# A change to a kernel

A Trainium2 kernel in raw Bass. Each change is traced through the code before it is run; then its result is given, and at the end why.

## The inputs

From the reference program:

~~~python
D_MODEL = 1024
BATCH = 1
SEQ = 512
DEPTH = 1
N_META = 16
POOL_WIDTH = D_MODEL // 2
POOL_WINDOWS = (2, 4, 8, 16)
POOL_GROUP = POOL_WIDTH // len(POOL_WINDOWS)
N_HEADS = 8
HEAD_DIM = 64
ATTN_WIDTH = N_HEADS * HEAD_DIM
Q_BLOCK = 128
RMS_EPS = 1e-6
IN_SIZES = (POOL_WIDTH, POOL_WIDTH, ATTN_WIDTH, ATTN_WIDTH, ATTN_WIDTH, ATTN_WIDTH, N_HEADS, D_MODEL, D_MODEL)
N_IN = 2 * POOL_WIDTH + 4 * ATTN_WIDTH + N_HEADS + 2 * D_MODEL
N_HEADS_2 = D_MODEL // HEAD_DIM
N_SB_HEADS = N_HEADS_2 // 2
N_CA_HEADS = N_HEADS_2 - N_SB_HEADS
D_SB = N_SB_HEADS * HEAD_DIM
D_CA = N_CA_HEADS * HEAD_DIM
D_IN = 3 * D_SB + 3 * D_CA
D_FF = 4 * D_MODEL
CHUNK = 64
LEFT_CHUNKS = 8
BAND = (LEFT_CHUNKS + 1) * CHUNK
REL_CLIP = 128
N_REL = 2 * REL_CLIP + 1
EPS = 1e-6
NEG_INF = -1e30
_drawn_inputs = setup_inputs
def setup_inputs(seed=0):
    out = dict(first_inputs(seed))
    for name, value in second_inputs(seed + 1).items():
        if name != "x":
            out[name + "_2"] = value
    return out
def setup_inputs(seed=0):
    import zlib
    import numpy as np
    out = dict(_drawn_inputs(seed))
    spreads = {}
    factors = {'meta_tokens': 3.465,
     'norm_g': 6.23,
     'final_norm_g': 2.872,
     'g_norm1_2': 8.0,
     'g_q_2': 8.0,
     'g_k_2': 8.0,
     'rel_bias_2': 8.0,
     'g_norm2_2': 8.0,
     'b_ada_2': 3.408}
    for name, (base, spread) in spreads.items():
        noise = np.random.default_rng([zlib.crc32(name.encode()), seed]).standard_normal(out[name].shape)
        drawn = base * np.exp(spread * noise) if base else spread * noise
        out[name] = __import__('jax').numpy.asarray(drawn.astype(out[name].dtype))
    for name, factor in factors.items():
        out[name] = (out[name] * factor).astype(out[name].dtype)
    return out
~~~

## The kernel

This version passes the check below. Parts that the changes do not touch are left out, as marked.

~~~python
from contextlib import ExitStack
import concourse.bass as bass
from concourse import mybir
F32 = mybir.dt.float32
F32R = mybir.dt.float32r
ALU = mybir.AluOpType
ACT = mybir.ActivationFunctionType
AX = mybir.AxisListType
D = 1024
SEQ = 512
META = 16
TOK = META + SEQ
# ... lines 13 to 28 left out
        for kh in range(2):
# ... lines 30 to 37 left out
        for kh in (1, 0):
# ... lines 39 to 46 left out
FG, CA, SB = range(8), range(8, 16), range(16, 24)
LAST_J = {h: -1 if h in FG else 0 for h in range(24)}
def n_score(h, i):
    return 4 * h + 4 - i
# ... lines 51 to 66 left out
AGE = dict(logits=1, max=2, exp=3, rcp=4, norm=5, sig=1, scan=3, weight=4, ph=1, pl=2, half=1, both=2, oh=3, ol=4,
# ... lines 68 to 72 left out
        for _ in range(n):
# ... lines 74 to 76 left out
def program(nc, x, xcols, wall, wf, poolw, params, fng, wada, crow_in, rel, out):
# ... lines 78 to 84 left out
    W_VCA, W_CA, W_VSB, W_SB, W_O, W_MLP = 28, 30, 34, 36, 40, 44
# ... lines 86 to 95 left out
    before = {W_OUT + 3: ("up", 16), W_VCA: ("up", 16), W_VCA + 1: over[W_OUT + 1], W_CA: over[W_OUT + 2],
              W_CA + 1: over[W_VCA + 1], W_MLP: ("value", n_turn(23, 0)), W_MLP + 2: over[W_O + 2]}
    for w_ in range(NH, NW):
        before.setdefault(w_, over[w_ - NH])
    with ExitStack() as ctx:
        def sb(name, shape, dt=F32, where=ctx):
            return where.enter_context(nc.sbuf_tensor(name, shape, dt))
        psum = ctx.enter_context(nc.psum_tensor("psum", [128, 8, 512], F32))
        bank = [psum[:, i, :] for i in range(8)]
# ... lines 105 to 129 left out
        mod = sb("mod", [128, 48])
# ... lines 131 to 134 left out
        c_ng, c_ps, c_g1, c_g2, c_gqk, c_bf, c_bada = (prm[:, 0:8], prm[:, 8:12], prm[:, 12:20], prm[:, 20:28],
# ... lines 136 to 163 left out
        x1 = sb("x1", [128, 4, D], where=w1)
# ... lines 165 to 167 left out
        ml = sb("ml", [128, 8, SEQ], F32R, where=w1a)
# ... lines 169 to 174 left out
        qk = sb("qk", [128, 2, 2, SEQ], where=b2a)
# ... lines 176 to 187 left out
        sq = two
        w2 = ExitStack()
        x2 = sb("x1b", [128, 4, D], where=w2)
        xn2 = sb("xnb", [128, 2, D], where=w2)
# ... lines 192 to 197 left out
        d = sems("dma_", "q0", "q1", "w0", "w1", "w2", "small", "wf", "pw", "c", "cb0", "cb1", "wa0", "wa1", "wa2", "wa3",
                 "crow",
                 "x0", "x1", "x2", "x3", "gf", "g0", "g1", "gt0", "gt1", "x4", "x5", "x6", "x7", "bt0", "bt1", "kd0", "kd1", "out")
        t = sems("pe_", "half", "ss0", "rb", "zh", "v", "f", "tpc", "za", "qz", "ku", "y", "g", "up", "out", "tp1",
                 "vca", "pq", "ss", "vsb", "o", "tp2", "w1", "w2", "score", "turn", "value")
        a = sems("act_", "wh", "sq0", "hh0", "rb", "hn", "wfh", "v", "f", "crow", "za", "qh", "kh", "z", "u", "zs", "yh", "g", "mh",
# ... lines 204 to 210 stand in the diff
            if w in (W_OUT + 3, W_VCA):
                i = 4 * (w - W_OUT - 3)
                return tuple(y[:, i:i + 4, :].rearrange("p a b -> p (a b)") for y in (ah, al))
            if w == W_MLP:
                return wx[:, 0, :], wx[:, 1, :]
            return wh[:, w % NH, :], wl[:, w % NH, :]
# ... lines 217 to 219 left out
        f_qk = {p: m for m, (kind, p) in enumerate(ORDER_1) if kind == "qk"}
        beats_f, first_f = beats_of(pieces_of(FG), [0] * 16 + [1] * 112 + [1, 2] * 16,
                                    lambda x: 0 if x is None else 16 * (f_qk[x[1] // 2] + 1) + 7)
        steps_s = 188
        beats_s, first_s = beats_of(
            pieces_of(CA) + pieces_of(SB), [1, 1, 1, 1, 2] * 22 + [1, 1] + [1, 2] * 24 + [2] * 7 + [4] * 5 + [1] * 16,
# ... lines 226 to 228 left out
        for x_ in beats_f + beats_s:
            if x_ and x_[0] == "T":
                n_ = n_turn(x_[1], x_[2])
                bk_ = (3, 6)[n_ % 2]
                turn_bank[n_] = (bk_, had[bk_])
                had[bk_] = n_
# ... lines 235 to 248 left out
        def off(h, i):
            m = META if h in FG else 0
            return sum(m + 128 * (j + 1) for j in range(i))
        PT = {0: 0, 1: 512, 2: 896, 3: 1152, -1: 1280}
        def head(h):
            if h in FG:
# ... lines 255 to 257 left out
        def block_p(h, i):
            m = META if h in FG else 0
            o = off(h, i)
            return head(h)[0][:, o:o + m + 128 * (i + 1)]
        def score_bank(h, i):
            return (4, 5, 4)[i] if h in FG else (5, 4, 5, 4)[i]
        def scores_at(h, i):
            m, n = META if h in FG else 0, 128 * (i + 1)
# ... lines 266 to 268 left out
        def small(h, i):
            c = 56 + 4 * (n_score(h, i) % 16)
            return sm[:, c:c + 1], sm[:, c + 1:c + 2], sm[:, c + 2:c + 3]
        def n_sb(h, i):
            return n_score(h, i) - 64
# ... lines 274 to 278 left out
            uppers[w_], lowers[w_] = {0: (0,), 1: (1,), 2: (2,), 3: (3,)}, {1: (0,), 2: (1,), 4: (2,), 5: (3,)}
        uppers[W_VSB + 1], lowers[W_VSB + 1] = {4: (0,), 5: (1,), 6: (2,), 7: (3,)}, {5: (0,), 6: (1,), 7: (2, 3)}
        uppers[W_O + 1], lowers[W_O + 1] = {3: (0,), 4: (1,), 5: (2,), 6: (3,)}, {4: (0,), 5: (1,), 6: (2,), 7: (3,)}
        def upper_at(w, s_):
            return uppers.get(w, UPPER).get(s_, ()) if w + 1 < NW else ()
        def lower_at(w, s_):
# ... lines 285 to 291 stand in the diff
                for part_ in range(2):
                    n_ = 16 * p_ + 8 * sub_ + part_
# ... lines 294 to 300 stand in the diff
                return n - 184, 2
            m = (n - 160) % 12
            i, kt = (m // 4, 4 + m % 4) if m < 8 else ((m - 8) // 2, (m - 8) % 2)
            return 2 * ((n - 160) // 12) + i, kt
        def out_bank(h):
            return bank[2 if h in SB and h % 2 else 7]
# ... lines 307 to 329 left out
        def _(e):
# ... lines 331 to 344 left out
            def row_of_c(h):
                if h > 1:
                    e.wait_ge(v["score"], n_score(h - 2, 0))
                e.dma_start(cb[:, h % 2, :], crows[h:h + 1, :].to_broadcast([128, TOK])).then_inc(d[f"cb{h % 2}"], 16)
            def twice(p):
                _, _, *keys = stacks(p)
                for i, k in enumerate(keys):
                    if i < 2:
                        e.wait_ge(a["kh"], 2 * p + i + 1)
                    else:
                        e.wait_ge(v["kl"], 2 * p + i - 1)
# ... lines 356 to 371 left out
            for i in range(4):
                e.dma_start(x1[:, i, :], x[128 * i:128 * i + 128, :]).then_inc(d[f"x{i}"], 16)
            e.dma_start(gf[:, :], fng.to_broadcast([128, D])).then_inc(d["gf"], 16)
            loads_to(W_OUT + 3 + NR)
            for i in range(4):
                e.wait_ge(a["xk"], i + 1)
                e.dma_start(kept[i], x1[:, i, :]).then_inc(d[f"x{4 + i}"], 16)
            def table(h):
                if h > 9:
                    e.wait_ge(v["score"], n_score(h - 2, 0))
# ... lines 382 to 398 left out
            for i in range(4):
                e.wait_ge(d[f"x{4 + i}"], 32)
                e.dma_start(x2[:, i, :], kept[i]).then_inc(d[f"x{i}"], 16)
            loads_to(len(units))
        @block.scalar
        def _(e):
# ... lines 405 to 417 left out
            def first_unit(c, n, done):
                part = slice(512 * c, 512 * (c + n))
                e.dma_start(raw[:, 0, part], wall[0][:, part]).then_inc(d[done], 16)
            def h_raw(kt):
                e.wait_ge(d[f"x{kt}"], 16)
                if kt == 0:
                    e.wait_ge(d["small"], 16)
                e.activation(hh[:, kt, 0:TOK], xt[:, kt, :], ACT.Copy, scale=c_ng[:, kt:kt + 1]).then_inc(a["hh0"], 1)
# ... lines 426 to 429 left out
            def h_first(kt):
# ... lines 431 to 435 left out
                e.activation(hh[:, kt, 0:TOK], xt[:, kt, :], ACT.Copy, scale=c_ng[:, kt:kt + 1]).then_inc(a["hn"], 1)
            def values(i):
# ... lines 438 to 441 left out
                e.activation(v2[0:r, i, :, 0:64], bank[i if i < 4 else 7][0:r, :].rearrange("p (h c) -> p h c", h=8),
                             ACT.Copy, scale=sm[0:r, 48 + i:49 + i]).then_inc(a["v"], 1)
            e.dma_start(prm[:, :], params).then_inc(d["small"], 16)
# ... lines 445 to 481 left out
            e.activation(fe[:, :], fe[:, :], ACT.Exp, scale=-1.0).then_inc(a["f"], 1)
            e.wait_ge(a["f"], 2)
            e.activation(fe[:, :], fe[:, :], ACT.Ln, bias=1.0).then_inc(a["f"], 1)
# ... lines 485 to 498 left out
            def queries(p, src, scale, parts=(0, 1)):
                upper = stacks(p)
                if p > 1 and 0 in parts:
                    e.wait_ge(t["score"], 8 * p - 8)
                for i in parts:
                    e.activation(upper[i][64 * i:64 * i + 64, :], src[64 * i:64 * i + 64, :], ACT.Copy,
                                 scale=scale).then_inc(a["qh"], 1)
            def keys(p, src, parts=(0, 1)):
                _, _, *upper = stacks(p)
                for i in parts:
                    dst = upper[i][64 * i:64 * i + 64, :]
                    if p < 4:
                        dst = dst.rearrange("p (a b) -> p a b", a=2)
# ... lines 512 to 519 stand in the diff
                e.activation(block_p(h, i), block_p(h, i), ACT.Copy, scale=mx).then_inc(a["norm"], 1)
            def sigmoids(h, i):
                n = 128 * (i + 1)
                gg = gb[n_score(h, i) % 2]
                e.wait_ge(t["score"], n_score(h, i))
                e.wait_ge(t["turn"], n_turn(h - 2, 0))
                e.activation(block_p(h, i), scores_at(h, i), ACT.Sigmoid).then_inc(a["sig"], 1)
# ... lines 527 to 530 left out
                e.activation(gg[:, 512 - n:512], scores_at(h, i), ACT.Sigmoid, scale=-1.0).then_inc(a["sig1"], 1)
            def turned(h, j):
                _, ph, _, _, _ = head(h)
                rows, w_ = (128 if j >= 0 else META), 512 - 128 * max(j, 0)
                bk, _ = turn_bank[n_turn(h, j)]
                e.wait_ge(t["turn"], n_turn(h, j))
                if h == 8:
                    e.wait_ge(v["xn1"], 4)
                elif h > 0:
# ... lines 540 to 546 left out
            def out_upper(h):
                y = head(h)[4]
                if h in FG:
                    e.wait_ge(v["oz"], h // 2 + 1)
                else:
                    e.wait_ge(v["o"], h + 1)
                    e.wait_ge(t["vca"], 4)
                e.activation(ah[:, y, :], tmp[:, 1, :], ACT.Copy).then_inc(a["oh"], 1)
            def beat(flat, b_):
                def at(age):
                    return flat[b_ - age] if b_ >= age else None
                if (x_ := at(AGE["norm"])) and x_[0] == "S" and x_[1] not in SB:
                    normalize(*x_[1:])
                if ends(x_ := at(AGE["oh_fg"])) and x_[1] in FG and x_[1] % 2:
                    out_upper(x_[1])
                if ends(x_ := at(AGE["oh"])) and x_[1] not in FG and x_[1] % 2:
                    out_upper(x_[1])
                if (x_ := at(AGE["exp"])) and x_[0] == "S" and x_[1] not in SB:
                    exp(*x_[1:])
                if (x_ := at(AGE["sig"])) and x_[0] == "S" and x_[1] in SB:
                    sigmoids(*x_[1:])
                if (x_ := at(AGE["ph"])) and x_[0] == "T":
                    turned(*x_[1:])
                if ends(x_ := at(AGE["half"])):
                    half_out(x_[1])
            def pool_gate(p, part):
                if part == 0:
                    e.wait_ge(v["y"], p + 1)
                    e.activation(z_raw[p], z_raw[p], ACT.Sigmoid).then_inc(a["zs"], 1)
                else:
                    e.wait_ge(v["yz"], p + 1)
                    e.wait_ge(t["score"], n_score(7, 0))
# ... lines 579 to 648 left out
            def squares(i, part):
                n = 2 * i + part
                if part == 0:
                    e.wait_ge(v["x1"], 4 + i + 1)
                else:
                    e.wait_ge(v["yk"], i + 1)
                e.wait_ge(a["n1"], n) if n else e.wait_ge(v["tile"], 40)
                e.activation(products, scaled[:, i % 2, :] if part else x1[:, i, :], ACT.Square, scale=1.0 / 32,
                             accum_out=sm[:, 120 + n:121 + n]).then_inc(a["n1"], 1)
            def keep(i):
                e.wait_ge(g["rs1"], 3 * i + 3)
                e.activation(x1[:, i, :], scaled[:, i % 2, :], ACT.Copy, scale=sm[:, 128 + 2 * i:129 + 2 * i]).then_inc(a["xk"], 1)
            def h_upper(i, b):
                e.wait_ge(v["t1"], 2 * i + b + 1)
# ... lines 663 to 666 left out
            def vca(i):
                e.wait_ge(t["vca"], i + 1)
                e.activation(v_ca[:, i, :, 0:64], bank[VCA_BANK[i]].rearrange("p (h c) -> p h c", h=8),
                             ACT.Copy).then_inc(a["vca"], 1)
# ... lines 671 to 693 left out
            vca(0)
# ... lines 695 to 697 left out
            vca(1)
            h_upper(3, 0)
            h_upper(3, 1)
            upper(W_CA, 2)
            vca(2)
            upper(W_CA, 3)
            vca(3)
            e.preload_act_table_set("natural_log_exp_and_others")
# ... lines 706 to 722 stand in the diff
                        e.wait_ge(v["qn"], 2 * p - 7)
# ... lines 724 to 730 stand in the diff
                for b_ in range(first_s[n], first_s[n + 1]):
                    beat(beats_s, b_)
                if n < 64 and k % 8 == 7:
# ... lines 734 to 740 stand in the diff
                elif n in VSB_OUT:
                    i = VSB_OUT.index(n)
                    e.wait_ge(t["vsb"], i + 1)
                    if i == 0:
                        e.wait_ge(v["kl"], 16)
                    e.activation(v_sb[:, i, :, 0:64], bank[VSB_BANK[i]].rearrange("p (h c) -> p h c", h=8),
                                 ACT.Copy).then_inc(a["vsb"], 1)
                if 96 <= n < 176 and n - 96 in SB_UPPER:
                    for p, sub, part in SB_UPPER[n - 96]:
                        e.wait_ge(t["pq"], 8 + 2 * p + sub + 1)
                        if sub:
                            keys(8 + p, bank[0], (part,))
                        else:
                            if p == 1:
                                e.wait_ge(t["value"], n_turn(15, 0))
                            queries(8 + p, bank[1], 0.125, (part,))
            for b_ in range(first_s[steps_s], end_s):
                beat(beats_s, b_)
            def squares_2(ch, i):
                n = 4 * ch + i
                e.wait_ge(v["x2"], 2 * n + 2)
                e.wait_ge(a["n3"], n) if n else e.wait_ge(t["value"], n_turn(23, 0))
                e.activation(junk_2, x2[:, i, 512 * ch:512 * ch + 512], ACT.Square, scale=1.0 / 32,
                             accum_out=sm[:, 136 + n:137 + n]).then_inc(a["n3"], 1)
            def h_upper_2(i, b):
                e.wait_ge(v["t2"], 2 * i + b + 1)
# ... lines 767 to 794 left out
            def relu_sq(n):
# ... lines 796 to 798 left out
                else:
                    e.wait_ge(v["hl2"], 8)
# ... lines 801 to 806 left out
            for q in range(4):
# ... lines 808 to 821 left out
                for m in range(4):
                    w = W_MLP + 8 * q + 4 + m
                    for s_ in range(8):
                        slot(w, s_)
                        if q == 3 and m % 2 and s_ % 2:
                            ch, i = m // 2, s_ // 2
                            e.wait_ge(v["x3"], 2 * (24 + 4 * ch + i) + 2)
                            e.dma_start(out[128 * i:128 * i + 128, 512 * ch:512 * ch + 512],
                                        x2[:, i, 512 * ch:512 * ch + 512]).then_inc(d["out"], 16)
            e.wait_ge(d["out"], 16 * 8)
        @block.vector
        def _(e):
# ... lines 834 to 838 left out
            def sum_up(m):
# ... lines 840 to 842 left out
                if m == 40:
                    e.wait_ge(t["score"], n_score(23, 0))
                e.tensor_tensor_reduce(out=products, in0=src, in1=crow, scale=1.0, scalar=0.0, op0=ALU.mult,
                                       op1=ALU.add, accum_out=sm[:, m:m + 1]).then_inc(v["tile"], 1)
                if m in (23, 39, 47):
                    lo = {23: 0, 39: 24, 47: 40}[m]
                    e.wait_ge(v["tile"], m + 1)
                    e.tensor_tensor(mod[:, lo:m + 1], sm[:, lo:m + 1], c_bada[:, lo:m + 1], ALU.add).then_inc(v["mod"], 1)
                if m in (23, 39):
                    s_ = m // 24
                    e.wait_ge(v["mod"], s_ + 1)
                    e.scalar_tensor_tensor(cols[:, s_, :], mod[:, 24 * s_ + 8:24 * s_ + 16], 1.0, (c_g1, c_g2)[s_],
                                           ALU.add, ALU.mult).then_inc(v["ada"], 1)
# ... lines 856 to 860 left out
            def h_lower_raw(kt):
                e.wait_ge(a["hh0"], kt + 1)
                e.scalar_tensor_tensor(hl[:, kt, 0:TOK], xt[:, kt, :], c_ng[:, kt:kt + 1], hh[:, kt, 0:TOK].bitcast(F32),
                                       ALU.mult, ALU.subtract).then_inc(v["hl0"], 1)
            def normed_first(kt):
                e.wait_ge(a["rb"], 1)
                e.tensor_tensor(xt[:, kt, :], xt[:, kt, :], rs[:, :], ALU.mult).then_inc(v["xn0"], 1)
            def h_lower_first(kt):
                e.wait_ge(a["hn"], kt + 1)
                e.scalar_tensor_tensor(hl[:, kt, 0:TOK], xt[:, kt, :], c_ng[:, kt:kt + 1], hh[:, kt, 0:TOK].bitcast(F32),
                                       ALU.mult, ALU.subtract).then_inc(v["hn"], 1)
# ... lines 872 to 878 left out
            def add_squares(kt):
# ... lines 880 to 882 left out
                e.tensor_tensor(acc[:, :], sqs[:, 0, :] if kt == 1 else acc[:, :], sqs[:, kt % 2, :],
                                ALU.add).then_inc(v["acc"], 1)
# ... lines 885 to 902 left out
            e.tensor_scalar(sm[0:META, 52:53], bank[4][0:META, 8:9], 1.0 / D, EPS, ALU.mult,
                            ALU.add).then_inc(v["ss0"], 1)
            e.wait_ge(g["rs0"], 2)
            for i in range(4):
                e.tensor_scalar(dg[:, i, :], ident[:, :], sm[:, 48 + i:49 + i], None, ALU.mult).then_inc(v["dg"], 1)
            e.tensor_scalar(dg[0:META, 4, 0:META], ident[0:META, 0:META], sm[0:META, 52:53], None,
                            ALU.mult).then_inc(v["dg"], 1)
# ... lines 910 to 918 left out
            e.tensor_tensor(fa[:, 0:META], bank[6][:, 0:META], rs[:, 0:META], ALU.mult).then_inc(v["f"], 1)
            e.tensor_tensor(fa[:, META:TOK], bank[5], rs[:, META:TOK], ALU.mult).then_inc(v["f"], 1)
            e.wait_ge(v["f"], 2)
            e.tensor_scalar(fa[:, :], fa[:, :], c_bf, None, ALU.add).then_inc(v["f"], 1)
# ... lines 923 to 927 left out
            e.tensor_tensor_scan(fc[:, :], ones[:, 0:1].to_broadcast([128, TOK]), fa[:, :], 0.0, ALU.mult, ALU.add).then_inc(v["scan"], 1)
            def gate(n):
                e.wait_ge(t["za"], n + 1)
                e.tensor_tensor(za[:, n, :], bank[n % 2], rs[:, META:TOK], ALU.mult).then_inc(v["za"], 1)
            def silu(n):
                e.wait_ge(a["za"], n + 1)
                e.tensor_tensor(za[:, n, :], tmp[:, n % 2, :], za[:, n, :], ALU.mult).then_inc(v["za"], 1)
# ... lines 935 to 956 left out
            def queries(p, src, scale, parts=(0, 1)):
                both = stacks(p)
                for i in parts:
                    rows, other = slice(64 * i, 64 * i + 64), slice(64 - 64 * i, 128 - 64 * i)
                    e.wait_ge(a["qh"], 2 * p + i + 1)
                    e.scalar_tensor_tensor(both[i][other, :], src[rows, :], scale, both[i][rows, :].bitcast(F32),
                                           ALU.mult, ALU.subtract).then_inc(v["ql"], 1)
            def keys(p, src, parts=(0, 1)):
                _, _, *both = stacks(p)
                for i in parts:
                    rows = slice(64 * i, 64 * i + 64)
                    dst, upper_ = both[2 + i][rows, :], both[i][rows, :].bitcast(F32)
                    if p < 4:
                        dst, upper_ = (x_.rearrange("p (a b) -> p a b", a=2) for x_ in (dst, upper_))
                    e.wait_ge(a["kh"], 2 * p + i + 1)
# ... lines 972 to 978 stand in the diff
                        e.wait_ge(d[f"cb{h % 2}"], 16 * (h // 2 + 1))
                        if h > 1:
                            e.wait_ge(t["turn"], n_turn(h - 2, -1))
                        elif h == 0:
                            e.wait_ge(v["cc"], 1)
                            e.wait_ge(t["f"], 2)
                    e.scalar_tensor_tensor(block_p(h, i), scores_at(h, i), ccol[:, i, h:h + 1],
                                           cb[:, h % 2, 0:META + n], ALU.add, ALU.subtract).then_inc(v["score"], 1)
                else:
                    if i == 3:
                        e.wait_ge(g["bt"], h - 7)
# ... lines 990 to 1005 stand in the diff
                e.reciprocal(mx, su).then_inc(v["rcp"], 1)
            def sticks(h, i):
                n = 128 * (i + 1)
                gg = gb[n_score(h, i) % 2][:, 512 - n:512]
                e.wait_ge(g["mask1"], 2 * n_sb(h, i))
                e.tensor_tensor_scan(gg[:, ::-1], gg[:, ::-1], ones[:, 0:1].to_broadcast([128, n]), 1.0, ALU.mult,
                                     ALU.mult).then_inc(v["scan_s"], 1)
            def stick_weights(h, i):
# ... lines 1014 to 1017 left out
                e.tensor_tensor(block_p(h, i), block_p(h, i), gb[n_score(h, i) % 2][:, 513 - n:513],
                                ALU.mult).then_inc(v["pw"], 1)
            def turned(h, j):
                _, ph, pl, _, _ = head(h)
                rows, w_ = (128 if j >= 0 else META), 512 - 128 * max(j, 0)
                bk, _ = turn_bank[n_turn(h, j)]
# ... lines 1024 to 1027 left out
            def both_out(h):
# ... lines 1029 to 1032 left out
                e.tensor_tensor(tmp[par:par + 64, 1, :], out_bank(h)[0:64, :], tmp[0:64, 0, :],
                                ALU.add).then_inc(v["o"], 1)
            def out_gate(h):
                e.wait_ge(v["o"], h + 1)
                e.tensor_tensor(tmp[:, 1, :], tmp[:, 1, :], za[:, h // 2, :], ALU.mult).then_inc(v["oz"], 1)
# ... lines 1038 to 1042 left out
            def beat(flat, b_):
                def at(age):
                    return flat[b_ - age] if b_ >= age else None
                if ends(x_ := at(AGE["ol_fg"])) and x_[1] in FG and x_[1] % 2:
                    out_lower(x_[1])
                if ends(x_ := at(AGE["ol"])) and x_[1] not in FG and x_[1] % 2:
                    out_lower(x_[1])
                if (x_ := at(AGE["weight"])) and x_[0] == "S" and x_[1] in SB:
                    stick_weights(*x_[1:])
                if (x_ := at(AGE["rcp"])) and x_[0] == "S" and x_[1] not in SB:
                    inverse_sum(*x_[1:])
                if (x_ := at(AGE["scan"])) and x_[0] == "S" and x_[1] in SB:
# ... lines 1055 to 1061 stand in the diff
                if ends(x_ := at(AGE["both"])):
                    both_out(x_[1])
                if (x_ := at(AGE["logits"])) and x_[0] == "S" and x_[1] not in SB:
                    logits(*x_[1:])
            def pool_sums(p, s_):
                n = p * (p + 3) // 2
                dd, lo = 1 << s_, (1 << (s_ + 1)) - 1
# ... lines 1069 to 1075 left out
                if s_ <= p:
                    e.tensor_tensor(us[s_ % 2][:, lo:TOK], src[:, lo:TOK], src[:, lo - dd:TOK - dd],
                                    ALU.add).then_inc(v["u"], 1)
                else:
                    e.scalar_tensor_tensor(us[(p + 1) % 2][:, META:TOK], us[p % 2][:, META:TOK], 1.0 / (2 << p),
                                           ub[:, META:TOK], ALU.mult, ALU.subtract).then_inc(v["u"], 1)
            def pool_out(p):
                e.wait_ge(t["y"], p + 1)
                e.scalar_tensor_tensor(y_raw[p], bank[2 if p == 3 else 0], c_ps[:, p:p + 1], z_raw[p], ALU.mult,
                                       ALU.mult).then_inc(v["y"], 1)
            def pool_gate(p, part):
                if part == 0:
                    e.wait_ge(a["zs"], p + 1)
                    e.tensor_tensor(y_raw[p], y_raw[p], z_raw[p], ALU.mult).then_inc(v["yz"], 1)
# ... lines 1090 to 1092 left out
            for n in range(steps_f):
# ... lines 1094 to 1096 left out
                if k == 9 and n < 128 and ORDER_1[n // 16][0] == "qk":
                    queries(ORDER_1[n // 16][1], bank[0], 0.125)
                if k == 1 and 16 <= n < 144 and ORDER_1[n // 16 - 1][0] == "qk":
# ... lines 1100 to 1116 left out
            e.tensor_tensor(crow, crow, products, ALU.mult).then_inc(v["crow"], 1)
            def merge(ee, i):
# ... lines 1119 to 1121 left out
                if i % 2 == 0:
                    if n:
                        e.wait_ge(a["mh"], n)
                        e.wait_ge(v["ml"], n)
                    else:
                        e.wait_ge(v["yl"], 4)
                e.tensor_tensor(two[:, i % 2, :], bank[up_bank(ee, i)], sg[:, i, :], ALU.mult).then_inc(v["m"], 1)
                if i % 2:
                    e.wait_ge(v["m"], 3 * n + 2)
                    e.tensor_tensor(two[:, 0, :], two[:, 0, :], two[:, 1, :], ALU.add).then_inc(v["m"], 1)
            def merge_lower(n):
                e.wait_ge(a["mh"], n + 1)
                e.tensor_tensor(ml[:, n, :], two[:, 0, :], mh[:, n, :].bitcast(F32), ALU.subtract).then_inc(v["ml"], 1)
# ... lines 1135 to 1148 left out
            def residual_1(ch, i):
# ... lines 1150 to 1153 left out
                e.tensor_tensor(o, bank[OUT_BANK[ch][i]], o, ALU.add).then_inc(v["x1"], 1)
# ... lines 1155 to 1162 left out
            def scale(i):
                if i > 1:
                    e.wait_ge(a["xk"], i - 1)
                    e.wait_ge(v["xn1"], i - 1)
# ... lines 1167 to 1169 left out
                e.wait_ge(v["x1"], 4 + i + 1)
                e.tensor_tensor(scaled[:, i % 2, :], x1[:, i, :], gf[:, :], ALU.mult).then_inc(v["yk"], 1)
            def norms(i):
                e.wait_ge(g["rs1"], 3 * i + 3)
                e.wait_ge(t["tp1"], i) if i else e.wait_ge(v["ol"], 4)
                e.tensor_scalar(normed, scaled[:, i % 2, :], sm[:, 129 + 2 * i:130 + 2 * i], None,
                                ALU.mult).then_inc(v["xn1"], 1)
            def h_mod(i, b):
                e.wait_ge(t["tp1"], i + 1)
                if i:
                    e.wait_ge(v["hl1"], 2 * i + b - 1)
                elif b == 0:
                    e.wait_ge(v["ada"], 1)
                    e.wait_ge(v["ml"], 8)
                for k in range(4):
                    kt = 4 * b + k
                    ins = e.tensor_scalar(two[:, b, 128 * k:128 * k + 128], bank[TURN_BANK[i % 2][b]][:, 128 * k:128 * k + 128],
                                          cols[:, 0, kt:kt + 1], mod[:, kt:kt + 1], ALU.mult, ALU.add)
                ins.then_inc(v["t1"], 1)
            def h_lower(i, b):
                e.wait_ge(a["hh1"], 2 * i + b + 1)
                part = (slice(None), slice(4 * b, 4 * b + 4), slice(META + 128 * i, META + 128 * i + 128))
                e.tensor_tensor(hl[part], two[:, b, :].rearrange("p (k c) -> p k c", k=4), hh[part].bitcast(F32),
                                ALU.subtract).then_inc(v["hl1"], 1)
            def vca(i):
                e.wait_ge(a["vca"], i + 1)
                e.tensor_tensor(v_ca[:, i, :, 64:128], bank[VCA_BANK[i]].rearrange("p (h c) -> p h c", h=8),
                                v_ca[:, i, :, 0:64].bitcast(F32), ALU.subtract).then_inc(v["vca"], 1)
# ... lines 1198 to 1200 left out
            scale(0)
# ... lines 1202 to 1205 left out
            scale(1)
# ... lines 1207 to 1209 left out
            scale(2)
# ... lines 1211 to 1216 left out
            scale(3)
# ... lines 1218 to 1224 left out
            vca(0)
# ... lines 1226 to 1230 left out
            vca(1)
# ... lines 1232 to 1234 left out
            h_lower(3, 1)
            lower(W_CA, 2)
            vca(2)
            lower(W_CA, 3)
            vca(3)
            for n in range(steps_s):
# ... lines 1241 to 1256 stand in the diff
                    if sub:
                        keys(8 + p, bank[0], (part,))
                    else:
# ... lines 1260 to 1277 stand in the diff
                                    v_sb[:, i, :, 0:64].bitcast(F32), ALU.subtract).then_inc(v["vsb"], 1)
            for b_ in range(first_s[steps_s], end_s):
                beat(beats_s, b_)
            def add_gated(j, bk, ready, n, ch, i, sem):
                o = x2[:, i, 512 * ch:512 * ch + 512]
                dst = tmp[:, n % 2, :]
# ... lines 1284 to 1287 left out
                elif n == 0:
# ... lines 1289 to 1293 left out
                e.tensor_tensor(dst, bank[bk], gt[:, j, 512 * ch:512 * ch + 512], ALU.mult).then_inc(sem, 1)
                e.wait_ge(sem, 2 * n + 1)
                e.tensor_tensor(o, o, dst, ALU.add).then_inc(sem, 1)
            def norm_2(i):
# ... lines 1298 to 1300 left out
                e.tensor_scalar(xn2[:, i % 2, :], x2[:, i, :], sm[:, 144 + i:145 + i], None,
                                ALU.mult).then_inc(v["xn2"], 1)
            def h_mod_2(i, b):
                e.wait_ge(t["tp2"], i + 1)
                if i:
                    e.wait_ge(v["hl2"], 2 * i + b - 1)
                elif b == 0:
                    e.wait_ge(v["ada"], 2)
                    e.wait_ge(v["qn"], 8)
                for k in range(4):
                    kt = 4 * b + k
                    ins = e.tensor_scalar(two[:, b, 128 * k:128 * k + 128],
                                          bank[TURN_BANK_2[i % 2][b]][:, 128 * k:128 * k + 128],
                                          cols[:, 1, kt:kt + 1], mod[:, 24 + kt:25 + kt], ALU.mult, ALU.add)
                ins.then_inc(v["t2"], 1)
            def h_lower_2(i, b):
                e.wait_ge(a["hh2"], 2 * i + b + 1)
                part = (slice(None), slice(4 * b, 4 * b + 4), slice(META + 128 * i, META + 128 * i + 128))
                e.tensor_tensor(hl[part], two[:, b, :].rearrange("p (k c) -> p k c", k=4), hh[part].bitcast(F32),
                                ALU.subtract).then_inc(v["hl2"], 1)
            def out_sum(ch, i):
                add_gated(0, W_O_BANK[ch][i], t["o"], 4 * ch + i, ch, i, v["x2"])
# ... lines 1323 to 1362 left out
            def square(n):
# ... lines 1364 to 1366 left out
                else:
                    e.wait_ge(v["score"], 64)
                e.scalar_tensor_tensor(s2[n % 2], bank[w1_bank(n)], 0.0, two[:, n % 2, :], ALU.max,
                                       ALU.mult).then_inc(v["r2"], 1)
# ... lines 1371 to 1397 left out
        def _(e):
# ... lines 1399 to 1413 left out
            def mask_fg(h, i):
                p = block_p(h, i)
                n = p.shape[1]
                e.wait_ge(v["score"], n_score(h, i))
                e.affine_select(out=p[:, n - 128:n], in_=p[:, n - 128:n], compare_op=ALU.is_ge, fill=NEG, base=0,
                                pattern=[[-1, 128]], channel_multiplier=1).then_inc(g["mask"], 1)
# ... lines 1420 to 1428 left out
            def gate_rows(s_):
                e.wait_ge(v["mod"], 2 * s_ + 1)
# ... lines 1431 to 1447 left out
            def load_tile(m):
                if m in range(4, 40) or m > 43:
                    e.wait_ge(v["tile"], m - 3)
                dst, loaded, _ = tile_of(m)
# ... lines 1452 to 1454 left out
            for i in range(4):
# ... lines 1456 to 1458 left out
                e.tensor_scalar(r[:, 0:1], m1, EPS, None, ALU.add).then_inc(g["rs1"], 1)
                e.wait_ge(a["n1"], 2 * i + 2)
                e.wait_ge(g["rs1"], 3 * i + 1)
                e.tensor_scalar(r[:, 1:2], r[:, 0:1], EPS, m2, ALU.mult, ALU.add).then_inc(g["rs1"], 1)
# ... lines 1463 to 1489 left out
        def _(e):
# ... lines 1491 to 1576 left out
            def score(h, i):
# ... lines 1578 to 1606 left out
            def turn(h, j):
# ... lines 1608 to 1612 left out
                else:
                    e.wait_ge(a["norm"], n_score(h, i0))
# ... lines 1615 to 1618 left out
                if h == 8 and j == 3:
                    e.wait_ge(v["vca"], 4)
# ... lines 1621 to 1625 left out
            def value(h, j):
                _, ph, pl, vals, _ = head(h)
                i0, rows, w_ = max(j, 0), (128 if j >= 0 else META), 512 - 128 * max(j, 0)
                lhs = vals[0:rows, j if j >= 0 else 4, :]
                if j == 3:
                    if h == 0:
                        e.wait_ge(v["v"], 5)
                    elif h == 8:
                        e.wait_ge(v["vca"], 4)
                    elif h == 16:
                        e.wait_ge(v["vsb"], 4)
                    if h == 17:
                        e.wait_ge(v["vsb"], 3)
# ... lines 1639 to 1650 left out
            def product(p):
# ... lines 1652 to 1656 left out
                else:
                    m = [kind for kind in ORDER_1].index(("uz", p)) + 1
                    e.wait_ge(*((a["z"], ORDER_1[m][1] + 1) if ORDER_1[m][0] == "uz" else (v["ql"], 2 * ORDER_1[m][1] + 2)))
                e.matmul(bank[2 if p == 3 else 0], pw[:, 128 * p:128 * p + 128], us[(p + 1) % 2][:, META:TOK],
                         start=True, stop=True).then_inc(t["y"], 1)
            for m in range(8):
                w = W_1 + m
                for k in range(16):
                    n = 16 * m + k
                    if k == 0:
# ... lines 1667 to 1671 left out
                        else:
                            e.wait_ge(v["ql"], 2 * ORDER_1[m - 1][1] + 2)
                        if m > 1 and ORDER_1[m - 2][0] == "uz":
                            e.wait_ge(v["y"], ORDER_1[m - 2][1] + 1)
                    if k == 8:
# ... lines 1677 to 1681 left out
                        else:
                            e.wait_ge(v["kl"], 2 * ORDER_1[m - 1][1] + 2)
# ... lines 1684 to 1745 left out
            for kh in range(2):
                w = W_OUT + kh
                for i in range(4):
                    if kh == 0 and i == 0:
                        e.wait_ge(v["m"], 22)
                    if kh == 0 and i == 3:
                        e.wait_ge(v["turn"], n_turn(7, -1))
                    for k in range(4):
                        if i == 0:
                            e.wait_ge(v["wl"], 4 * w + k + 1)
                            e.wait_ge(v["ml"], 4 * kh + k + 1)
                        ins = by_rows(w, k, 4 * kh + k, bank[OUT_BANK[0][i]], (mh, ml), 128 * i, 128,
                                      kh == 0 and k == 0, kh == 1 and k == 3)
                    if kh:
                        ins.then_inc(t["out"], 1)
                if kh == 0:
                    ins.then_inc(t["half"], 1)
            def out_block(i):
                if i == 0:
                    e.wait_ge(v["m"], 24)
                for kt in range(8):
# ... lines 1767 to 1769 left out
                    ins = by_rows(w, kt % 4, kt, bank[OUT_BANK[1][i]], (mh, ml), 128 * i, 128, kt == 0, kt == 7)
                ins.then_inc(t["out"], 1)
            def turn_block(i):
                e.wait_ge(v["xn1"], i + 1)
                if i < 2:
                    e.wait_ge(v["x1"], 2 * i + 2)
                else:
                    e.wait_ge(v["t1"], 2 * i - 2)
# ... lines 1778 to 1781 left out
            def vca_block(i):
                for kt in range(8):
# ... lines 1784 to 1786 left out
                    if kt % 4 == 0:
                        e.wait_ge(v["hl1"], 2 * i + kt // 4 + 1)
                    ins = by_rows(w, kt % 4, kt, bank[VCA_BANK[i]], (hh, hl), META + 128 * i, 128, kt == 0, kt == 7)
                ins.then_inc(t["vca"], 1)
# ... lines 1791 to 1799 left out
            turn_block(3)
            vca_block(2)
            vca_block(3)
            for n in range(steps_s):
                w, k = W_CA + n // 16, n % 16
                if n < 64:
# ... lines 1806 to 1813 stand in the diff
                    if k % 8 == 7:
                        ins.then_inc(t["pq"], 1)
                elif n < 96:
# ... lines 1817 to 1823 stand in the diff
                    if i == 3 and kt == 3:
                        ins.then_inc(t["half"], 1)
                    if kt == 7:
                        ins.then_inc(t["vsb"], 1)
                elif n < 160:
                    p, sub = (n - 96) // 16, k // 8
                    if k % 8 == 0:
                        if p:
                            e.wait_ge(v["kl"] if sub else v["ql"], 16 + 2 * p)
                        else:
                            e.wait_ge(v["vsb"], 4 if sub else 2)
# ... lines 1835 to 1837 left out
                else:
                    i, kt = o_step(n)
                    w = W_O + (kt < 4)
                    if kt == 4:
                        e.wait_ge(*((v["ql"], 24), (v["kl"], 24), (a["sig1"], 32), (a["sig1"], 32))[i])
                    if i == 0:
                        e.wait_ge(v["wl"], 4 * w + kt % 4 + 1)
                        e.wait_ge(v["ol"], 8 if kt > 3 else 9 + kt)
# ... lines 1846 to 1853 stand in the diff
                    else:
                        e.wait_ge(v["vca"], 3)
                    e.matmul(bank[2], blk[:, :], sq[:, sub, :], start=True, stop=True).then_inc(t["ss"], 1)
                for b_ in range(first_s[n], first_s[n + 1]):
                    beat(beats_s[b_])
            for b_ in range(first_s[steps_s], end_s):
# ... lines 1860 to 1864 left out
            def turn_2(i):
                e.wait_ge(v["xn2"], i + 1)
                if i > 1:
                    e.wait_ge(v["t2"], 2 * i - 2)
                for kt in range(8):
                    ins = e.transpose(bank[TURN_BANK_2[i % 2][kt // 4]][:, 128 * (kt % 4):128 * (kt % 4) + 128],
                                      xn2[:, i % 2, 128 * kt:128 * kt + 128], ident[:, :])
# ... lines 1872 to 1891 left out
            def hidden(sub, c0, n):
                for k in range(8):
                    if c0 == 0 and sub == 1 and k == 2:
                        turn_2(3)
                    if c0 == 0 and k % 4 == 0:
                        e.wait_ge(v["hl2"], 5 + k // 4)
                    elif k % 4 == 0:
                        e.wait_ge(v["hl2"], 7 + k // 4)
# ... lines 1900 to 1906 left out
            for q in range(4):
# ... lines 1908 to 1918 left out
                for m in range(4):
                    w, ch, kh = W_MLP + 8 * q + 4 + m, m // 2, m % 2
                    for i in range(4):
                        for k in range(4):
                            if i == 0:
                                e.wait_ge(v["wl"], 4 * w + k + 1)
                                if ch == 0:
                                    e.wait_ge(v["sl"], 8 * q + 4 * kh + k + 1)
# ... lines 1927 to 1979 left out
~~~

## The check

Each version is built for the chip and then run in the instruction-level simulator with its race detector on. The run must end, and the outputs must be finite and agree with the reference within bounds. A version can fail by a data race, a semaphore race, a deadlock, NaN or inf, wrong values, a read of memory that it has not written, or a refusal by the build. The simulator fills memory that was never written with NaN and refuses most reads of bytes that still belong to an earlier tile.

## Change 1, to the kernel above

~~~diff
--- before.py
+++ after.py
@@ -204,7 +204,7 @@
                  "n1", "xk", "hh1", "vca", "sq", "ln", "sq_s", "vsb", "n3", "hh2", "r", "sh",
                  "exp", "norm", "sig", "sig1", "turn", "o", "oh")
         v = sems("dve_", "wl", "acc", "ss0", "dg", "xn0", "hl0", "hn", "wfl", "v", "f", "scan", "crow", "cc", "za", "u", "y", "yz", "yl", "m",
-                 "ml", "tile", "mod", "ada", "x1", "yk", "xn1", "t1", "hl1", "vca", "q", "qn", "ql", "kl", "vsb", "x2", "xn2", "t2", "hl2",
+                 "ml", "tile", "mod", "ada", "x1", "yk", "xn1", "t1", "hl1", "vca", "qn", "ql", "kl", "vsb", "x2", "xn2", "t2", "hl2",
                  "r2", "sl", "x3", "score", "max", "rcp", "scan_s", "pw", "turn", "o", "oz", "ol")
         g = sems("pool_", "const", "rs0", "rs1", "rs3", "mask", "mask1", "bt", "gb")
         def home(w):
@@ -285,7 +285,9 @@
             return lowers.get(w, LOWER).get(s_, ()) if w + 1 < NW else ()
         def vsb_step(n):
             m = n - 64
-            return (m % 2, m // 2) if m < 16 else (2 + m // 4 % 2, m % 4 + 4 * ((m - 16) // 8))
+            return 2 * (m // 16) + m // 4 % 2, m % 4 + 4 * (m % 16 // 8)
+        SQUARES = {8 * n_ + 7: (n_ // 2, n_ % 2) for n_ in range(8)}
+        LAG_SUM, LAG_ROOT, LAG_NORM = 2, 3, 4
         SB_UPPER, SB_LOWER = {}, {}
         for p_ in range(4):
             for sub_ in range(2):
@@ -294,7 +296,7 @@
                     SB_UPPER.setdefault(n_ + 7, []).append((p_, sub_, part_))
                     SB_LOWER.setdefault(n_ + (9 if p_ == 3 and sub_ else 10), []).append((p_, sub_, part_))
         TURN_BANK_2 = ((1, 0), (4, 5))
-        VSB_OUT = (79, 80, 91, 95)
+        VSB_OUT = (75, 79, 91, 95)
         VSB_BANK, W_O_BANK = (0, 1, 2, 0), ((1, 0, 4, 5), (2, 3, 6, 7))
         def o_step(n):
             if n >= 184:
@@ -512,8 +514,12 @@
                     e.activation(dst, src[64 * i:64 * i + 64], ACT.Copy).then_inc(a["kh"], 1)
             def exp(h, i):
                 mx, su, nmx = small(h, i)
-                e.wait_ge(v["max"], n_score(h, i))
-                e.activation(block_p(h, i), block_p(h, i), ACT.Exp, bias=nmx, accum_out=su).then_inc(a["exp"], 1)
+                if h in FG:
+                    e.wait_ge(v["max"], n_score(h, i))
+                else:
+                    e.wait_ge(v["score"], n_score(h, i))
+                e.activation(block_p(h, i), block_p(h, i), ACT.Exp, bias=nmx, scale=1.0 if h in FG else -1.0,
+                             accum_out=su).then_inc(a["exp"], 1)
             def normalize(h, i):
                 mx, su, nmx = small(h, i)
                 e.wait_ge(v["rcp"], n_score(h, i))
@@ -706,17 +712,14 @@
             def inverse(p, sub):
                 e.wait_ge(t["ss"], 2 * p + sub + 1)
                 e.activation(sq[:, sub, :], bank[2], ACT.Ln, scale=1.0 / 64, bias=eps[:, :]).then_inc(a["ln"], 1)
+                e.wait_ge(a["ln"], 2 * p + sub + 1)
+                e.activation(sq[:, sub, :], sq[:, sub, :], ACT.Exp, scale=-0.5).then_inc(a["sq_s"], 1)
             for n in range(steps_s):
                 w, k = W_CA + n // 16, n % 16
                 if k % 2:
                     slot(w, k // 2)
-                if 16 <= n < 80:
-                    if k == 2:
-                        inverse(n // 16 - 1, 0)
-                    if k == 4:
-                        inverse(n // 16 - 1, 1)
-                        e.wait_ge(a["ln"], 2 * (n // 16))
-                        e.activation(sq[:, :, :], sq[:, :, :], ACT.Exp, scale=-0.5).then_inc(a["sq_s"], 1)
+                if n - LAG_ROOT in SQUARES:
+                    inverse(*SQUARES[n - LAG_ROOT])
                 if 16 <= n < 80 and k in (6, 8, 10, 12):
                     p, part = 3 + n // 16, (k // 2 - 3) % 2
                     if k < 10:
@@ -724,7 +727,7 @@
                         if k == 6 and p == 4:
                             e.wait_ge(v["yk"], 4)
                             e.wait_ge(v["xn1"], 4)
-                        queries(p, qk[:, p % 2, 0, :], 1.0, (part,))
+                        queries(p, qk[:, p % 2, 0, :], 0.125, (part,))
                     else:
                         e.wait_ge(v["qn"], 2 * p - 6)
                         keys(p, qk[:, p % 2, 1, :], (part,))
@@ -734,7 +737,7 @@
                     p, sub = n // 16, k // 8
                     e.wait_ge(t["pq"], 2 * p + sub + 1)
                     if p:
-                        e.wait_ge(v["qn"], 2 * p)
+                        e.wait_ge(v["qn"], 2 * p + sub - 1)
                     else:
                         e.wait_ge(v["hl1"], 8)
                     e.activation(sq[:, sub, :], bank[sub], ACT.Square).then_inc(a["sq"], 1)
@@ -972,7 +975,7 @@
                     e.tensor_tensor(dst, src[rows], upper_, ALU.subtract).then_inc(v["kl"], 1)
             def logits(h, i):
                 n = 128 * (i + 1)
-                mx, _, _ = small(h, i)
+                _, _, nmx = small(h, i)
                 e.wait_ge(t["score"], n_score(h, i))
                 if h in FG:
                     if i == 3:
@@ -990,16 +993,12 @@
                         if h > 9:
                             e.wait_ge(t["turn"], n_turn(h - 2, 0))
                     e.tensor_tensor_reduce(out=block_p(h, i), in0=scores_at(h, i), in1=bt[h % 2][:, 512 - n:512],
-                                           scale=1.0, scalar=-3.0e38, op0=ALU.add, op1=ALU.max,
-                                           accum_out=mx).then_inc(v["score"], 1)
+                                           scale=-1.0, scalar=3.0e38, op0=ALU.add, op1=ALU.min,
+                                           accum_out=nmx).then_inc(v["score"], 1)
             def maximum(h, i):
-                mx, _, nmx = small(h, i)
-                if h in FG:
-                    e.wait_ge(g["mask"], n_score(h, i))
-                    e.tensor_reduce(nmx, block_p(h, i), AX.X, ALU.max, negate=True).then_inc(v["max"], 1)
-                else:
-                    e.wait_ge(v["score"], n_score(h, i))
-                    e.tensor_scalar(nmx, mx, -1.0, None, ALU.mult).then_inc(v["max"], 1)
+                _, _, nmx = small(h, i)
+                e.wait_ge(g["mask"], n_score(h, i))
+                e.tensor_reduce(nmx, block_p(h, i), AX.X, ALU.max, negate=True).then_inc(v["max"], 1)
             def inverse_sum(h, i):
                 mx, su, _ = small(h, i)
                 e.wait_ge(a["exp"], n_score(h, i))
@@ -1055,7 +1054,7 @@
                     sticks(*x_[1:])
                 if ends(x_ := at(AGE["gate"])) and x_[1] in FG and x_[1] % 2:
                     out_gate(x_[1])
-                if (x_ := at(AGE["max"])) and x_[0] == "S" and x_[1] not in SB:
+                if (x_ := at(AGE["max"])) and x_[0] == "S" and x_[1] in FG:
                     maximum(*x_[1:])
                 if (x_ := at(AGE["pl"])) and x_[0] == "T":
                     turned(*x_[1:])
@@ -1241,16 +1240,21 @@
                 w, k = W_CA + n // 16, n % 16
                 if k % 2:
                     slot(w, k // 2)
-                if 16 <= n < 80 and k in (5, 6):
-                    p, sub = n // 16 - 1, k - 5
-                    e.wait_ge(a["sq_s"], p + 1)
-                    e.wait_ge(v["q"], 2 * p + sub + 1)
-                    e.tensor_tensor(qk[:, p % 2, sub, :], qk[:, p % 2, sub, :], sq[:, sub, :],
-                                    ALU.mult).then_inc(v["qn"], 1)
+                if n - LAG_NORM in SQUARES:
+                    p, sub = SQUARES[n - LAG_NORM]
+                    e.wait_ge(a["sq_s"], 2 * p + sub + 1)
+                    if sub == 0 and p == 0:
+                        for j in range(4):
+                            e.wait_ge(d[f"x{4 + j}"], 32)
+                    if sub == 0 and p > 1:
+                        e.wait_ge(a["kh"], 2 * p + 6)
+                        e.wait_ge(v["kl"], 2 * p + 6)
+                    e.scalar_tensor_tensor(qk[:, p % 2, sub, :], bank[sub], c_gqk[:, sub:sub + 1], sq[:, sub, :],
+                                           ALU.mult, ALU.mult).then_inc(v["qn"], 1)
                 if 16 <= n < 80 and k in (7, 9, 11, 13):
                     p, part = 3 + n // 16, (k // 2 - 3) % 2
                     if k < 10:
-                        queries(p, qk[:, p % 2, 0, :], 1.0, (part,))
+                        queries(p, qk[:, p % 2, 0, :], 0.125, (part,))
                     else:
                         keys(p, qk[:, p % 2, 1, :], (part,))
                 for p, sub, part in SB_LOWER.get(n - 96, ()):
@@ -1260,18 +1264,7 @@
                         queries(8 + p, bank[1], 0.125, (part,))
                 for b_ in range(first_s[n], first_s[n + 1]):
                     beat(beats_s, b_)
-                if n < 64 and k % 8 == 7:
-                    p, sub = n // 16, k // 8
-                    e.wait_ge(a["sq"], 2 * p + sub + 1)
-                    if sub == 0 and p == 0:
-                        for j in range(4):
-                            e.wait_ge(d[f"x{4 + j}"], 32)
-                    if sub == 0 and p > 1:
-                        e.wait_ge(a["kh"], 2 * p + 6)
-                        e.wait_ge(v["kl"], 2 * p + 6)
-                    e.tensor_scalar(qk[:, p % 2, sub, :], bank[sub], c_gqk[:, sub:sub + 1], (0.125, 1.0)[sub],
-                                    ALU.mult, ALU.mult).then_inc(v["q"], 1)
-                elif n in VSB_OUT:
+                if n in VSB_OUT:
                     i = VSB_OUT.index(n)
                     e.wait_ge(a["vsb"], i + 1)
                     e.tensor_tensor(v_sb[:, i, :, 64:128], bank[VSB_BANK[i]].rearrange("p (h c) -> p h c", h=8),
@@ -1806,8 +1799,7 @@
                     p, sub = n // 16, k // 8
                     if k % 8 == 0:
                         if p:
-                            e.wait_ge(v["q"], 2 * p + sub - 1)
-                            e.wait_ge(a["sq"], 2 * p + sub - 1)
+                            e.wait_ge(v["qn"], 2 * p + sub - 1)
                         else:
                             e.wait_ge(v["vca"], sub + 1)
                     ins = by_cols(w, sub, k % 8, bank[sub], META, SEQ, k % 8 == 0, k % 8 == 7, sub == 0)
@@ -1817,7 +1809,7 @@
                     i, kt = vsb_step(n)
                     w = W_VSB + kt // 4
                     if kt == 0:
-                        e.wait_ge(*((v["q"], 7), (v["q"], 8), (a["ln"], 8), (v["vsb"], 1))[i])
+                        e.wait_ge(*((v["qn"], 7), (v["qn"], 8), (a["ln"], 8), (v["vsb"], 1))[i])
                     if i == 0:
                         e.wait_ge(v["wl"], 4 * w + kt % 4 + 1)
                     ins = by_rows(w, kt % 4, kt, bank[VSB_BANK[i]], (hh, hl), META + 128 * i, 128, kt == 0, kt == 7)
@@ -1846,8 +1838,8 @@
                     ins = by_rows(w, kt % 4, kt, bank[W_O_BANK[0][i]], (ah, al), 128 * i, 128, kt == 4, False)
                     if i == 3 and kt == 7:
                         ins.then_inc(t["half"], 1)
-                if 16 <= n < 80 and k in (1, 3):
-                    p, sub = n // 16 - 1, k // 2
+                if n - LAG_SUM in SQUARES:
+                    p, sub = SQUARES[n - LAG_SUM]
                     e.wait_ge(a["sq"], 2 * p + sub + 1)
                     if p or sub:
                         e.wait_ge(a["ln"], 2 * p + sub)
~~~

### Trace

1. Hunks in order.
- Semaphore `v["q"]` is removed.
- `vsb_step` is reordered. `SQUARES` = {7:(0,0), 15:(0,1), ..., 63:(3,1)} and lags 2, 3, 4 are added.
- `VSB_OUT` goes from (79, 80, 91, 95) to (75, 79, 91, 95).
- ACT `exp`: heads outside FG wait on `v["score"]` and use scale -1.
- ACT `inverse`: Ln then Exp per half of `sq`, one `sq_s` each.
- ACT `queries`: scale 0.125; the square's wait becomes `qn >= 2p+sub-1`.
- DVE `logits`: CA heads accumulate a min into `nmx`; `maximum` serves FG only.
- DVE: the normalisation reads `bank[sub]` directly and writes `qk`; the old copy is removed.
- PE: bank reuse waits on `qn`; the sum of squares (bank 2) moves to `SQUARES` + 2.

2. Normalisation chain, first trip (p=0, sub=0). PE ends bank 0 at step 7 with `pq`=1. ACT squares it into `sq[:,0]` at step 7 (`sq`=1). PE at step 9 waits `sq >= 1` and `vca >= 3`, then writes bank 2. ACT at step 10 waits `ss >= 1` and runs Ln, then Exp after `ln >= 1`, giving `sq_s`=1. DVE at step 11 waits `sq_s >= 1`, then reads bank 0 and `sq[:,0]`. Could ACT and DVE read bank 0 at once? No: the Square precedes `ss`, which precedes `sq_s`, which DVE awaits.

3. Reuse, middle trip (p=2, sub=0). PE at step 32 waits `qn >= 3`, which is (1,0): DVE step 27. ACT squares into `sq[:,0]` at step 39 after `qn >= 3`, so the reader of that half is done. DVE at step 43 waits `kh >= 10` and `kl >= 10`, which are `keys(4)` (steps 26, 28 on ACT; 27, 29 on DVE), the last users of `qk[:,0]`. Last trip (3,1): PE step 65, ACT step 66, DVE step 67. Nothing waits on a later step of another engine here.

4. The removed DVE block's waits were `sq`, `x4..x7 >= 32`, and `kh`/`kl`. `sq` is implied by `sq_s`; the rest are in the new block. The printed waits on `v["q"]` were all replaced or removed.

5. Operands of the new `scalar_tensor_tensor`: one PSUM tensor (`bank[sub]`), one SBUF tensor (`sq`) and a [128,1] column. The Trainium skill's PSUM page says a VectorE instruction may take at most one tensor input from PSUM; this one takes exactly one. The factor 0.125 leaves the copy and reappears in both `queries` calls, so upper and lower parts agree.

6. CA softmax: `scale=-1.0`, `op0=ALU.add`, `op1=ALU.min`, start 3.0e38. The block holds -(s+b), `nmx` its minimum, which is -max. Exp of -1 times the block plus `nmx` is exp(s+b-max). `exp` waits `score >= n_score`, raised by the instruction that writes both. The values hold.

7. `vsb_step` by hand: m=0..3 gives i=0, kt 0..3; m=4..7 gives i=1, kt 0..3; m=8..11 gives i=0, kt 4..7; m=12..15 gives i=1, kt 4..7; m=16..31 is i=2, 3 as before. So `t["vsb"]` reaches 1 at PE step 75, 2 at 79, 3 at 91, 4 at 95, which matches `VSB_OUT`. PE starts i=1 at step 68 with `qn >= 8`, raised at DVE step 67; that is consistent.

8. Weights for i=0 in `W_VSB + 1` are now needed at steps 72, 73, 74, 75. If the table {1:(0,), 2:(1,), 4:(2,), 5:(3,)} covers that unit, DVE splits them at steps 67, 69, 73, 75, the last at the start of step 75, before its beats. The loop header for that table is left out, so nothing rests on it.

9. The move of the first `VSB_OUT` entry from 79 to 75 shifts ACT's copy with all its waits. ACT's branch is unchanged:
`e.wait_ge(t["vsb"], i + 1)`; `if i == 0: e.wait_ge(v["kl"], 16)`; then the copy.
So ACT at step 75 now waits for `kl >= 16`. Who raises it to 16?

10. DVE `keys(p, ...)` increments `kl` once per part, so pair p ends at 2p+2, and 16 is the second part of p=7. Its call is under `16 <= n < 80 and k in (7, 9, 11, 13)` with `p, part = 3 + n // 16, (k // 2 - 3) % 2`. For n=64..79, p=7. k=11 gives part 0 (step 75), k=13 gives part 1 (step 77). So `kl`=16 comes from DVE step 77, and that instruction first does `e.wait_ge(a["kh"], 2 * p + i + 1)`, that is `kh >= 16`.

11. ACT raises `kh` in its own `keys` at k=10 and 12: step 74 (part 0, `kh`=15) and step 76 (part 1, `kh`=16). ACT's queue reaches step 76 only after step 75, where it sits on `kl >= 16`. The cycle is: ACT step 75 needs DVE step 77, which needs ACT step 76. Before the change the branch ran at step 79, after 76, and the wait was satisfiable.

12. Could another line lift `kl` to 16 sooner? `queries` raises `ql`, not `kl`. The SB keys (p >= 8) come under `SB_LOWER`, at n >= 96. FG keys cover p=0..3 and end at 8, as the waits `2 * p + 2` show. So `kl` is at most 15 at that point. DVE also blocks by itself at step 75, where its VSB branch waits `a["vsb"] >= 1`, due from the stuck ACT copy. So DVE does not even reach step 77.

13. Weighing: the rebuilt normalisation, the bank reuse and the negated softmax close. The stuck wait in ACT step 75 does not depend on timing: two in-order queues wait on each other on every schedule. No race or wrong value is certain before it. The forecast is a deadlock.

Verdict before the run: it deadlocks (chance of passing: 3 in 100).

### Result

The version deadlocked.

~~~text
DeadlockException: Deadlock detected!
simulate(): machine quiescent with 32 timeline(s) still parked — deadlock:
  core 0 I-1355: parked on SemWait { wait: SyncWait { sync_type: semaphore, id: 228, ant_name: Some("dve_kl"), wait_mode: sem_ge_imm, wait_value: Some(16), wait_reg: None }, receive_overhead_ns: 8 }
  core 0 I-232: parked on SemWait { wait: SyncWait { sync_type: semaphore, id: 171, ant_name: Some("act_kh"), wait_mode: sem_ge_imm, wait_value: Some(16), wait_reg: None }, receive_overhead_ns: 0 }
  core 0 I-3624: parked on SemWait { wait: SyncWait { sync_type: semaphore, id: 185, ant_name: Some("act_vsb"), wait_mode: sem_ge_imm, wait_value: Some(1), wait_reg: None }, receive_overhead_ns: 7 }
[cut]
~~~

## Trying a fix

Steps 9 to 12 found this: the wait on dve_kl for 16 is ACT's at step 75, the wait on act_vsb for 1 is DVE's there, and act_kh for 16 fits the printed `twice`. The list is cut. VSB_OUT must put the copy after the keys.

~~~diff
--- before.py
+++ after.py
@@ -297,5 +297,5 @@
                     SB_LOWER.setdefault(n_ + (9 if p_ == 3 and sub_ else 10), []).append((p_, sub_, part_))
         TURN_BANK_2 = ((1, 0), (4, 5))
-        VSB_OUT = (75, 79, 91, 95)
+        VSB_OUT = (79, 80, 91, 95)
         VSB_BANK, W_O_BANK = (0, 1, 2, 0), ((1, 0, 4, 5), (2, 3, 6, 7))
         def o_step(n):
~~~

ACT raises kh to 16 at step 76 and DVE raises kl to 16 at step 77, so the copy at step 79 finds both. PE has raised vsb to 1 at step 75 and to 2 at step 79, and reuses bank 0 only at step 84 after v["vsb"] reaches 1. The new PE order and the rebuilt normalisation stay. A race or an unprinted count behind the deadlock remains possible, but the printed waits close. Chance of passing: 88 in 100.

The patched version passed the check.

The run confirms that the cycle is gone and that no second fault shows in the simulator; the patched version was not run on a chip. The patch cures the fault. It takes back the whole `VSB_OUT` hunk, and so the earlier places of both copies. By the printed order, the first copy could also stand at step 77, after DVE's keys, and the second at 79; this was not tried.

## Why change 1 failed

The rule comes from the code and from the Trainium skill's PSUM page, where ScalarE and VectorE queues are strict FIFO: a wait cannot be met by an increment that depends on a later instruction of the same queue. The original kernel had the same `kl` wait at step 79, after ACT step 76 and DVE step 77. By the FIFO rule a chip would hang too (not run).

The trace in hindsight. Steps 9 to 11 decided it, and recounted they hold. Step 12 also placed DVE's own stop at step 75. Step 8 used a table whose loop header is left out and rested nothing on it. The patched version keeps the rebuilt normalisation, the negated softmax and the new `vsb_step` of steps 2 to 8, so in the simulator those did not fail; that settles nothing about a chip.

To carry over. When a change moves an instruction block earlier in a static step schedule, move its waits with it on paper: for each one find the step that supplies the count, and check that this supplier does not depend on a later step of the same in-order queue.
